# A change to a kernel

A Trainium2 kernel in raw Bass. Each change is traced through the code before it is run; then its result is given, and at the end why.

## The inputs

From the reference program:

~~~python
D_MODEL = 1024
BATCH = 1
SEQ = 512
DEPTH = 1
HEAD_DIM = 64
MIX_WIDTH = D_MODEL
N_GROUPS = 4
GROUP_WIDTH = MIX_WIDTH // N_GROUPS
HEADS_PER_GROUP = GROUP_WIDTH // HEAD_DIM
FOX_HEADS = HEADS_PER_GROUP
MOBA_HEADS = HEADS_PER_GROUP
SB_HEADS = HEADS_PER_GROUP
SWA_HEADS = HEADS_PER_GROUP
SWA_KV_HEADS = SWA_HEADS // 2
SWA_KV_WIDTH = SWA_KV_HEADS * HEAD_DIM
QUERY_BLOCK = 128
MOBA_BLOCK = 256
MOBA_TOPK = 3
MOBA_QUERY_CHUNK = 32
SWA_WINDOW = 128
NUM_BUCKETS = 32
REL_MAX_DISTANCE = 1024
RMS_EPS = 1e-6
FORGET_BIAS_INIT = 2.0
NEG_INF = -1e30
ATTN_SCALE = HEAD_DIM ** -0.5
SPLIT_SIZES = (
    GROUP_WIDTH, GROUP_WIDTH, GROUP_WIDTH, FOX_HEADS, GROUP_WIDTH,
    GROUP_WIDTH, GROUP_WIDTH, GROUP_WIDTH, GROUP_WIDTH,
    GROUP_WIDTH, GROUP_WIDTH, GROUP_WIDTH, GROUP_WIDTH,
    GROUP_WIDTH, SWA_KV_WIDTH, SWA_KV_WIDTH, GROUP_WIDTH,
)
IN_WIDTH = sum(SPLIT_SIZES)
N_NSA_HEADS = 8
N_KV_HEADS = 2
GQA_GROUP = N_NSA_HEADS // N_KV_HEADS
N_BRANCHES = 3
def setup_inputs(seed=0):
    out = dict(first_inputs(seed))
    for name, value in second_inputs(seed + 1).items():
        if name != "x":
            out[name + "_2"] = value
    return out
def setup_inputs(seed=0):
    import zlib
    import numpy as np
    out = dict(_drawn_inputs(seed))
    spreads = {}
    factors = {'norm_gain': 5.256,
     'b_forget': 5.201,
     'fox_qk_gain': 8.0,
     'moba_qk_gain': 8.0,
     'swa_qk_gain': 8.0,
     'sinks': 64.0,
     'rel_bias': 6.99,
     'cmp_pos_k_2': 64.0,
     'gmlp_ln_b_2': 200.0,
     'rel_bias_2': 39.853,
     'norm_mix_pre_2': 8.0,
     'norm_mix_post_2': 21.85,
     'norm_ffn_pre_2': 8.0,
     'norm_ffn_post_2': 25.487,
     'cmp_w1_k_2': 8.0,
     'cmp_w2_k_2': 8.0,
     'cmp_pos_v_2': 8.0,
     'cmp_w1_v_2': 7.229,
     'cmp_w2_v_2': 4.146,
     'gmlp_ln_g_2': 64.0,
     'gmlp_b_s_2': 53.232}
    for name, (base, spread) in spreads.items():
        noise = np.random.default_rng([zlib.crc32(name.encode()), seed]).standard_normal(out[name].shape)
        drawn = base * np.exp(spread * noise) if base else spread * noise
        out[name] = jnp.asarray(drawn.astype(out[name].dtype))
    for name, factor in factors.items():
        out[name] = (out[name] * factor).astype(out[name].dtype)
    return out
~~~

## The kernel

This version passes the check below. Parts that the changes do not touch are left out, as marked.

~~~python
from contextlib import ExitStack
import numpy as np
import concourse.bass as bass
from concourse import mybir
F32 = mybir.dt.float32
F32R = mybir.dt.float32r
BF16 = mybir.dt.bfloat16
ALU = mybir.AluOpType
ACT = mybir.ActivationFunctionType
AX = mybir.AxisListType
P = 128
SEQ = 512
D = 1024
NT = SEQ // P
KD = D // P
HD = 64
# ... lines 17 to 22 left out
NCMP = 31
# ... lines 24 to 80 left out
    for phase, chunks in (("in1", CHUNKS1), ("out1", W_OUT), ("in2", CHUNKS2), ("out2", W_OUT)):
        for c, cols in enumerate(chunks):
# ... lines 83 to 97 left out
def halves(phase):
    return HALVES.get(phase, (0, 1))
def k_tile(phase, n):
    return 4 * halves(phase)[n // 4] + n % 4
def make_timeline(first, n_slots):
    tl = []
# ... lines 104 to 106 left out
    def mm(phase, c, n, per=1):
# ... lines 108 to 116 left out
    queue = {n: [] for n in range(200)}
    def at(tick, *steps):
        queue[tick] += list(steps)
# ... lines 120 to 125 left out
        step = 2 if name == "fox" else 1
# ... lines 127 to 152 left out
        tl.extend(x for x in steps if order(x) <= 1)
# ... lines 154 to 157 left out
        tl.extend(x for x in steps if order(x) > 1)
        queue[tick] = []
    def out_product(phase, after, begun):
        hf = halves(phase)[1]
        for c in range(2):
            for n in range(KD):
# ... lines 164 to 171 left out
                if c == 0 and 1 <= n < 3:
                    for t in ((0,), (1, 2, 3))[n - 1]:
                        if after and t < 2:
                            tl.append(("gx", phase, t + 2, hf))
                        tl.append(("xt", phase, t, hf))
                if c == 1 and after:
                    if n == 3:
                        tl.extend(("gx", after, t, 0) for t in range(NT))
                    for t in {4: (0,), 5: (1, 2), 6: (3,)}.get(n, ()):
                        tl.append(("xt", after, t, 0))
            if phase == "out1" or c == 0:
                tl.append(("ev", phase, c))
# ... lines 184 to 209 stand in the diff
    for tick in range(64, 80):
        if 68 <= tick < 68 + begun:
            flush(tick, "out1", 0, tick - 68)
        else:
            flush(tick)
        if tick in (65, 66):
            for t in (2 * (tick - 65), 2 * (tick - 65) + 1):
                tl.append(("xt", "out1", t, 0))
    out_product("out1", "in2", begun)
# ... lines 219 to 305 left out
    for t in range(NT):
        tl.extend([("sq", "ffn", t), ("yf", t, 0), ("ms", "ffn", t), ("yf", t, 1), ("post", "ffn", t)])
    tl.insert(tl.index(("qa", "swa", 0)), ("zero", "swa"))
    return tl
def hybrid_two_block_kernel(nc, a, c, out):
    groups, first, n_slots = slots_and_groups()
    timeline = make_timeline(first, n_slots)
    nth, seen = {}, {}
    def kind(step):
        k = step[0]
# ... lines 316 to 325 stand in the diff
        def sem(name):
            return ctx.enter_context(nc.semaphore(name))
        BASE = 16512
        def at(name, kb, shape, dtype=F32):
            return nc.alloc_sbuf_tensor_at(name, [P] + shape, dtype, offset=BASE + int(kb * 1024))
        XT = at("XT", 0, [KD, 2, SEQ], F32R)
        WR = at("WR", 32, [RING, 2, 512], F32R)
        RAW = at("RAW", 56, [2, 4, 512])
        R1 = at("R1", 72, [NT, D])
        R2 = at("R2", 88, [NT, D])
# ... lines 336 to 341 left out
        gain = [at("gain0", 107.75, [D]), at("gain1", 111.75, [D])]
        sq = at("sq", 115.75, [512])
        st = at("st", 117.75, [456])
        ONES_AT = 117.75 + 456 / 256
        V_AT = int((139 - ONES_AT) * 256)
# ... lines 347 to 352 left out
        ones_up = at("ones_up", ONES_AT, [2 * (V_AT + NT * 896)])
        V1 = ones_up[:, V_AT:V_AT + NT * 896].rearrange("p (t n) -> p t n", t=NT)
# ... lines 355 to 358 left out
        QK1 = {"fox": qk_fox, "moba": qk_moba, "sb": qk_fox, "swa": qk_swa}
        bias_moba = at("bias_moba", 177, [4, 512])
        bias_swa = at("bias_swa", 185, [4, 256])
# ... lines 362 to 374 stand in the diff
        tab_parts = at("tab_parts", 117.75 + 560 / 256, [16], F32R)
        nat2 = at("nat2", 143, [NT, 512])
# ... lines 377 to 431 left out
        psum = ctx.enter_context(nc.psum_tensor("psum", [P, 8, 512], F32))
        MM = [psum[:, i, :] for i in range(4)]
        SC = [psum[:, 4, :], psum[:, 5, :]]
        TR = psum[:, 6, :]
        OB = psum[:, 7, :]
        XB = [psum[:, 4 + i, :] for i in range(4)]
        WINDOWS = psum[:, 6:8, :].rearrange("p b n -> p (b n)")
        SET = [[psum[:, i, :] for i in range(4)], [psum[:, 4 + i, :] for i in range(4)]]
        rows_d = nc.dram_tensor("rows_scratch", [20, 640], F32, kind="Internal").ap()
# ... lines 441 to 447 stand in the diff
        s_raw = [sem("raw_landed0"), sem("raw_landed1")]
        s_rows = sem("rows_stored")
# ... lines 450 to 470 left out
        gelu_done = sem("gelu_done")
        high_done = sem("qk_high_parts")
# ... lines 473 to 479 stand in the diff
        yga_done = sem("first_half_times_gains")
        yg_done = sem("second_half_times_gains")
# ... lines 482 to 491 left out
        xt_lo = sem("xt_lo")
# ... lines 493 to 512 left out
        tab_out = sem("tables_out")
        setup_dve = sem("setup_dve")
# ... lines 515 to 535 left out
        for step in timeline:
# ... lines 537 to 572 left out
        GROUP_AT = [0, 512, 1024]
# ... lines 574 to 609 left out
        for step in timeline:
# ... lines 611 to 613 left out
        for step in timeline:
# ... lines 615 to 662 left out
        def wait_bank(eng, phase, ch, t):
            if t < NT - 1:
                eng.wait_ge(bank_full, (NT - 1) * chunk_ends.index(("mm", phase, ch, KD - 1)) + t + 1)
# ... lines 666 to 669 left out
        def take_transposed(eng, step):
            _, name, h, g = step
# ... lines 672 to 675 left out
                same = prev[0] in HEADS and HEADS[prev[0]][0] is HEADS[name][0]
                eng.wait_ge(o_in, nth[("O", *prev, g) if same else last_o(prev)] + 1)
            dst, src = probT[:, GROUP_AT[g]:GROUP_AT[g] + w], TR[:, 0:w]
# ... lines 679 to 686 stand in the diff
            if step[0] == "xt":
                xt_before[step] = by_bank.get(xt_bank(step))
                by_bank[xt_bank(step)] = step
        def wait_rows(eng, phase, hf, count):
            eng.wait_ge(count, nth["xt", phase, 3, hf] + 1)
        o_heads = {}
        n_heads = 0
        for step in timeline:
# ... lines 695 to 700 left out
        def _(sp):
            def bcast(dst, src, n):
                return sp.dma_start(dst, src.rearrange("o n -> o n").broadcast_to([P, n]))
            x_v = a["x"].rearrange("o (t p) d -> p (o t) d", p=P)
            raw_count = [0, 0]
            def load_group(g):
                phase, chunk, n_part, s0, w = groups[g]
                part = n_part if phase == "down" else halves(phase)[n_part]
# ... lines 709 to 711 left out
                dst = RAW[:, g % 2, :, :]
                if phase == "down":
                    src = W[0, 256 * chunk:256 * chunk + 256, :].rearrange("(k p) (h n) -> p k h n", p=P, h=2)
                    sp.dma_start(dst.rearrange("p (k h) n -> p k h n", h=2), src).then_inc(s_raw[g % 2], 16)
                    raw_count[g % 2] += 16
# ... lines 717 to 722 stand in the diff
                    raw_count[g % 2] += 16
                    col += n
            def load_tables():
                sp.dma_start(tab1[0:32, :], a["rel_bias"]).then_inc(s_tab, 16)
                sp.dma_start(tab2[0:32, :], a["rel_bias_2"]).then_inc(s_tab, 16)
                for name, lo, n in (("hot_full", 0, 640), ("hot_band", 640, 384), ("hot_t5", 1024, 640)):
                    sp.dma_start(hots[0:33, lo:lo + n], c[name]).then_inc(s_tab, 16)
            def small_loads():
                sp.dma_start(tri_raw[:, 0:512], c["tri_ones"]).then_inc(s_const, 16)
                sp.dma_start(tri_raw[:, 512:640], c["suffix"]).then_inc(s_const, 16)
# ... lines 733 to 739 left out
                bcast(b_forget, a["b_forget"], 4).then_inc(s_const, 16)
                bcast(minus_sinks, a["sinks"], 4).then_inc(s_const, 16)
            def store_rows():
                sp.wait_ge(tab_out, 4)
                sp.dma_start(rows_d[0:4, 0:640], rows[0:4, 0:640]).then_inc(s_rows, 16)
                sp.dma_start(rows_d[4:8, 0:384], rows[4:8, 640:1024]).then_inc(s_rows, 16)
                sp.dma_start(rows_d[8:16, 0:640], rows[0:8, 1024:1664]).then_inc(s_rows, 16)
            def replicate_full(lo):
                for h in range(lo, lo + 4):
                    sp.dma_start(rep_d[h], rows_d[h:h + 1, :].broadcast_to([P, 640])).then_inc(s_rep, 16)
# ... lines 750 to 752 left out
            def replicate_band():
                for h in range(4):
                    sp.dma_start(repb_d[h], rows_d[4 + h:5 + h, 0:384].broadcast_to([P, 384])).then_inc(s_rep, 16)
# ... lines 756 to 774 left out
            def load_x_again():
                sp.wait_ge(sc_in, nth["S", "swa", 3, 1] + 1)
                sp.dma_start(x_again[:, :, :], x_v).then_inc(s_xa, 16)
            def load_w1(which):
                if which == "k":
                    wait_evacuated(sp, ("ev", "out1", 1))
# ... lines 781 to 795 left out
            def load_gmlp():
                sp.wait_ge(w_used, first["in2", 4] + KD)
                sp.dma_start(ws_nat[:, :, :], a["gmlp_w_s_2"].rearrange("o g t s -> t (o g) s")).then_inc(s_gm_in, 16)
                bcast(ln_g[:, :], a["gmlp_ln_g_2"], 512).then_inc(s_gm_in, 16)
                bcast(ln_b[:, :], a["gmlp_ln_b_2"], 512).then_inc(s_gm_in, 16)
            def spread_r():
                sp.wait_ge(r_ready, nth["ms", "gu"] + 1)
                sp.wait_ge(gx_done, nth["gx", "gu", 3, 1] + 1)
# ... lines 804 to 806 left out
                sp.dma_start(r_bc[:, :], r_d.broadcast_to([P, SEQ])).then_inc(rbc_done, 16)
            def load_gain(n, name, pre):
                if pre is not None:
                    sp.wait_ge(pre[0], pre[1])
                bcast(gain[n][:, :], a[name], D).then_inc(s_gain, 16)
            index = {(phase, chunk, part): g for g, (phase, chunk, part, _, _) in enumerate(groups)}
            before = {
                index["in1", 1, 0]: [small_loads],
                index["in1", 2, 0]: [store_rows],
                index["in1", 3, 0]: [replicate_moba],
                index["in1", 3, 1]: [load_bias_moba],
                index["in1", 4, 0]: [load_small2],
                index["in1", 4, 1]: [replicate_band],
# ... lines 820 to 826 stand in the diff
                                     lambda: load_gain(0, "norm_ffn_pre_2", (gx_done, nth["gx", "in2", 3, 1] + 1))],
# ... lines 828 to 842 stand in the diff
            for t in range(NT):
                for hf in range(2):
                    cols = slice(512 * hf, 512 * hf + 512)
                    sp.wait_ge(post_dve, 2 * t + hf + 1)
                    sp.dma_start(out_v[:, t, cols], R2[:, t, cols]).then_inc(s_out, 16)
# ... lines 848 to 851 left out
        def _(pe):
# ... lines 853 to 856 left out
            def distance_rows():
                pe.wait_ge(hots_rounded, 1)
                for n, (bank, table) in enumerate(((SC[0], tab1_parts), (SC[1], tab1_parts), (TR, tab_parts), (OB, tab_parts))):
                    lo, hi = (0, 512, 1024, 1536, 1664)[n:n + 2]
                    for x in range(2):
                        last = pe.matmul(bank[0:8, 0:hi - lo], table[0:33, 8 * x:8 * x + 8], hots_r[0:33, lo:hi],
                                         start=x == 0, stop=x == 1)
                    last.then_inc(tab_done, 1)
            def wait_tr(step):
                if nth[step]:
                    pe.wait_ge(tr_out, nth[step])
                else:
                    pe.wait_ge(tab_out, 3)
            def wait_sc(step):
                if nth[step] >= 2:
# ... lines 872 to 878 stand in the diff
                    if part == 0:
                        pe.wait_ge(hot_r, 1)
                        pe.wait_ge(tr_out, nth["T", "swa", 3, 1] + 1)
                        pe.wait_ge(o_out, o_total1)
                        pe.wait_ge(xt_lo, nth["xt", "out1", 3, 1] + 1)
# ... lines 884 to 889 left out
                elif what == "xt":
                    _, phase, t, hf = step
                    kind_, i = xt_bank(step)
                    bank = MM[i] if kind_ == "mm" else XB[i]
                    if xt_before[step]:
                        pe.wait_ge(xt_lo, nth[xt_before[step]] + 1)
# ... lines 896 to 901 stand in the diff
                            wait_evacuated(pe, ("ev", "in2", 4))
                            pe.wait_ge(sc_out, nth["gm", 3] + 1)
                        elif (phase, hf) == ("out1", 1):
                            pe.wait_ge(tr_out, nth["T", "swa", 3, 1] + 1)
                            pe.wait_ge(sc_out, nth["S", "swa", 3, 1] + 1)
                            pe.wait_ge(o_out, o_total1)
                        elif (phase, hf) == ("out2", 0):
                            pe.wait_ge(tr_out, seen["tr"])
                            pe.wait_ge(sc_out, seen["sc"])
                            pe.wait_ge(o_out, n_heads)
# ... lines 912 to 918 stand in the diff
                        last = pe.transpose(bank[:, P * q:P * q + P], src[:, P * k:P * k + P], ident[:, :])
                    last.then_inc(xt_in, 1)
                elif what in ("mm", "mq"):
                    _, phase, ch, n = step[:4]
                    s = first[phase, ch] + n
                    if phase == "down":
                        if DOWN_TILES - BY_ROWS["down", DOWN_TILES - 1] <= ch < DOWN_TILES - 1:
                            continue
# ... lines 927 to 950 left out
                        continue
                    by_rows = BY_ROWS.get((phase, ch), 1)
                    if KD - by_rows <= n < KD - 1:
                        continue
# ... lines 955 to 958 left out
                    elif ("mq", phase, ch, n, 1) in nth:
                        tiles = [0]
# ... lines 961 to 967 stand in the diff
                        if ch >= 2:
                            wait_evacuated(pe, ("ev", phase, ch - 2))
                    prev = ("ev", phase, ch - 1) if ch else {"in2": ("ev", "out1", 1)}.get(phase)
                    for t in tiles:
                        if n == 0 and prev and phase != "gu":
# ... lines 973 to 975 left out
                            pe.wait_ge(ev_act if who == "act" else ev_dve, done - len(mine) + mine.index(t) + 1)
# ... lines 977 to 991 left out
                elif what == "qt":
                    _, name, t = step
# ... lines 994 to 1027 left out
                elif what == "S":
                    _, name, h, g = step
# ... lines 1030 to 1049 left out
                elif what == "T":
                    _, name, h, g = step
# ... lines 1052 to 1058 left out
                elif what == "O":
                    _, name, h, g = step
# ... lines 1061 to 1082 left out
                elif what == "Z":
                    _, h, g = step
# ... lines 1085 to 1095 left out
                elif what == "F":
                    _, h, g = step
# ... lines 1098 to 1186 left out
        def _(act):
# ... lines 1188 to 1198 left out
                    group_of[s0 + q] = (g, q, w, raw_seen[g % 2])
            for step in timeline:
                what = step[0]
# ... lines 1202 to 1211 stand in the diff
                    if (phase, hf) == ("gu", 0):
                        wait_bank(act, "out2", 1, t)
                    elif t == 0 and phase != "in1":
                        p0, c0 = {"out1": ("in1", 7), "in2": ("out1", 1), "out2": ("in2", 4), "gu": ("out2", 1)}[phase]
                        act.wait_ge(w_used, first[p0, c0] + 4 * (halves(p0).index(hf) + 1))
                        if (phase, hf) == ("out2", 0):
# ... lines 1218 to 1220 left out
                    act.activation(XT[:, 4 * hf:4 * hf + 4, 0, P * t:P * t + P],
                                   (MM[i] if kind_ == "mm" else XB[i]).rearrange("p (q n) -> p q n", q=4), ACT.Copy).then_inc(xt_hi, 1)
                elif what == "qt" and step[1] in ("q", "slc", "win"):
                    _, name, t = step
# ... lines 1225 to 1237 left out
                elif what == "sqa":
                    t = step[1]
                    if t == 0:
                        wait_evacuated(act, ("ev", "out2", 0))
                        act.wait_ge(tr_in, seen["tr"])
                    act.activation(squares[:, t, :], R1[:, t, 0:512], ACT.Square, scale=D ** -0.5, accum_out=ss_a[:, t:t + 1]).then_inc(sqa_done, 1)
                elif what == "sq":
                    _, name, t = step
                    junk = (squares_gu if name == "gu" else prob)[:, t % 2, 0:D]
# ... lines 1247 to 1253 stand in the diff
                            act.wait_ge(tr_in, nth["T", "swa", 3, 1] + 1)
                            wait_evacuated(act, ("ev", "out1", 1))
                        act.activation(junk, R2[:, t, :], ACT.Square, accum_out=ss[:, t:t + 1]).then_inc(sq_done, 1)
                    elif name == "mix":
                        wait_bank(act, "out2", 1, t)
                        if t == 0:
                            act.wait_ge(sqa_done, NT)
                        act.activation(squares[:, t, :], MM[t], ACT.Square, scale=D ** -0.5, accum_out=ss[:, t:t + 1]).then_inc(sq_done, 1)
                    elif name == "gu":
# ... lines 1263 to 1265 left out
                        act.activation(junk, R2[:, t, :], ACT.Square, scale=D ** -0.5, accum_out=ms_x[:, t:t + 1]).then_inc(sq_done, 1)
                    else:
# ... lines 1268 to 1270 left out
                        act.activation(gated[:, 0, :], SET[0][t], ACT.Square, scale=D ** -0.5, accum_out=ss_a[:, t:t + 1]).then_inc(ffn_sq, 1)
                        act.wait_ge(down_rows, 2 * t + 2)
                        act.activation(gated[:, 1, :], SET[1][t], ACT.Square, scale=D ** -0.5, accum_out=ss[:, t:t + 1]).then_inc(ffn_sq, 1)
                elif what == "ycopy":
                    t = step[1]
                    act.wait_ge(yg_done, t + 1)
                    act.activation(R1[:, t, 512:D], MM[t], ACT.Copy).then_inc(y_copied, 1)
                elif what == "ev":
                    _, phase, ch = step
                    if phase == "gu":
# ... lines 1281 to 1283 left out
                        continue
                    if (phase, ch) in (("in1", 0), ("in2", 0)):
                        act.wait_ge(r_ready, nth["ms", phase, 0] + 1)
                    if (phase, ch) == ("in2", 0):
                        act.wait_ge(sq_done, nth["sq", "in2", 3] + 1)
                    if (phase, ch) == ("in1", 4):
                        act.wait_ge(tr_in, nth["qt", "moba", 3] + 1)
                    if (phase, ch) == ("in1", 2):
                        act.wait_ge(tr_in, nth["qt", "fox", 3] + 1)
# ... lines 1293 to 1300 stand in the diff
                    if (phase, ch) == ("in2", 3):
                        act.wait_ge(sc_in, nth["hidden", 1] + 1)
                        act.wait_ge(sc_out, nth["cmpkv",] + 1)
                    if (phase, ch) == ("out2", 0):
                        act.wait_ge(xt_in, nth["xt", "out2", 3, 0] + 1)
                    for t in range(NT):
                        if evac_engine(phase, ch, t) != "act":
                            continue
# ... lines 1309 to 1316 left out
                elif what == "S":
                    _, name, h, g = step
# ... lines 1319 to 1335 left out
                elif what == "F":
                    _, h, g = step
                    act.wait_ge(tr_out, nth[step] + 1)
                    if g == 0:
                        act.wait_ge(o_in, nth[last_o(("sb", h - 1) if h else ("moba", 3))] + 1)
# ... lines 1341 to 1379 left out
        def _(dve):
# ... lines 1381 to 1388 left out
            dve.memset(tab2[32:33, :], 1.0).then_inc(setup_dve, 1)
            dve.wait_ge(setup_dve, 1)
            dve.sem_inc(setup_dve, 1)
            def setup():
# ... lines 1393 to 1402 left out
                last.then_inc(setup_dve, 1)
                dve.wait_ge(setup_dve, 3)
            for step in timeline:
# ... lines 1406 to 1413 left out
                if what == "rows_out":
                    for n, bank in enumerate((SC[0], SC[1], TR, OB)):
                        lo, hi = (0, 512, 1024, 1536, 1664)[n:n + 2]
                        dve.wait_ge(tab_done, n + 1)
                        dve.tensor_scalar(rows[0:8, lo:hi], bank[0:8, 0:hi - lo], -1.0, None, ALU.mult).then_inc(tab_out, 1)
                if step == ("ev", "in1", 0):
                    setup()
                if step == ("gx", "in2", 0, 0):
# ... lines 1422 to 1434 stand in the diff
                            dve.wait_ge(gate_silu, NT * (hf + 1))
                            last_head = ("O", "moba", 3, 2) if hf == 0 else ("O", "swa", 3, 1)
                            dve.wait_ge(o_out, o_heads[last_head])
                        ins = dve.tensor_tensor(R2[:, t, cols], R2[:, t, cols], R1[:, t, cols], ALU.mult)
                    elif phase == "in2":
                        if t == 0:
                            wait_evacuated(dve, ("ev", "out1", hf))
                            dve.wait_ge(s_gain, 32)
                        ins = dve.tensor_tensor(R1[:, t, cols], R2[:, t, cols], gain[0][:, cols], ALU.mult)
                    else:
                        if hf == 0:
                            dve.wait_ge(r_ready, nth["ms", "mix", t] + 1)
# ... lines 1447 to 1452 left out
                    ins.then_inc(gx_done, 1)
                elif what == "ms":
                    name = step[1]
                    t = step[2] if len(step) > 2 else None
                    if name == "gu":
                        dve.wait_ge(sq_done, nth["sq", name, 3] + 1)
                        link(dve.tensor_scalar(ms_x, ms_x, EPS, None, ALU.add))
                        dve.tensor_scalar(eps_x, ms_x, EPS, None, ALU.mult).then_inc(ms_ready, 1)
                    elif name in ("in1", "in2"):
                        dve.wait_ge(sq_done, nth["sq", name, 3] + 1)
                        dve.tensor_scalar(ss, ss, 1.0 / D, EPS, ALU.mult, ALU.add).then_inc(ms_ready, 1)
                    else:
                        if name == "mix":
                            dve.wait_ge(sq_done, nth["sq", name, t] + 1)
# ... lines 1467 to 1472 left out
                elif what == "xg":
                    t = step[1]
                    if t == 0:
                        dve.wait_ge(s_gain, 48)
# ... lines 1477 to 1494 left out
                elif what == "yf":
                    _, t, hf = step
                    cols = slice(512 * hf, 512 * hf + 512)
                    if t == 0 and hf == 0:
                        dve.wait_ge(s_gain, 80)
# ... lines 1500 to 1503 left out
                elif what == "cmp_bias":
                    dve.wait_ge(cmp_in, 1)
                    link(dve.memset(cmp_bias[:, :, :, :], MASK))
                    for i in range(NT):
                        at_ = 16 * (24 - 8 * i)
                        w = WINDOWS[:, at_:at_ + 16 * NCMP].rearrange("p (n x h) -> p n x h", x=2, h=8)
                        dst = cmp_bias[:, i, :, 0:NCMP].rearrange("p h n -> p n h")
# ... lines 1511 to 1513 left out
                elif what == "xt":
                    _, phase, t, hf = step
# ... lines 1516 to 1518 left out
                    dve.tensor_tensor(XT[:, 4 * hf:4 * hf + 4, 1, P * t:P * t + P],
                                      (MM[i] if kind_ == "mm" else XB[i]).rearrange("p (q n) -> p q n", q=4), hi_part.bitcast(F32),
                                      ALU.subtract).then_inc(xt_lo, 1)
                elif what == "ev":
                    _, phase, ch = step
                    if phase == "gu":
# ... lines 1525 to 1533 left out
                            if ch == 0:
                                dve.wait_ge(tr_in, seen["tr"])
                            last = dve.tensor_tensor(actT[:, 2 * ch + m, :], SET[ch % 2][2 + m], gated[:, m, :], ALU.mult)
# ... lines 1537 to 1544 stand in the diff
                    if (phase, ch) == ("in1", 4):
                        dve.wait_ge(tr_in, nth["qt", "moba", 3] + 1)
                    if (phase, ch) == ("in1", 5):
# ... lines 1548 to 1553 left out
                    if (phase, ch) == ("out2", 0):
                        dve.wait_ge(xt_in, nth["xt", "out2", 3, 0] + 1)
                    if (phase, ch) in (("in1", 0), ("in2", 0)):
                        dve.wait_ge(r_ready, nth["ms", phase, 0] + 1)
                    if (phase, ch) == ("in2", 0):
                        dve.wait_ge(sq_done, nth["sq", "in2", 3] + 1)
                    for t in range(NT):
# ... lines 1561 to 1563 left out
                        if phase == "out1":
                            dve.wait_ge(s_xa, 16)
                            cols = slice(512 * ch, 512 * ch + 512)
                            dve.tensor_tensor(R2[:, t, cols], MM[t], x_again[:, t, cols], ALU.add).then_inc(ev_dve, 1)
# ... lines 1568 to 1571 left out
                elif what == "qa":
                    _, name, t = step
                    wait_evacuated(dve, ("ev", "in1", {"fox": 0, "moba": 2, "swa": 5}[name]))
# ... lines 1575 to 1577 left out
                elif what == "qb":
                    _, name, t = step
                    dve.wait_ge(r_ready, nth["qa", name, t] + 1)
                    v = qk_nat[:, t, :].rearrange("p (h d) -> p h d", d=HD)
                    dve.tensor_tensor(v, v, rr8.unsqueeze(2).broadcast_to([P, 8, HD]), ALU.mult).then_inc(qn_done, 1)
                elif what == "qt":
                    _, name, t = step
# ... lines 1585 to 1639 left out
                elif what == "S":
                    _, name, h, g = step
# ... lines 1642 to 1678 left out
                elif what == "O":
                    _, name, h, g = step
# ... lines 1681 to 1691 left out
                    if name in ("slc", "win"):
                        gc = 4 * (3 * h + (1 if name == "slc" else 2))
                        link(dve.tensor_tensor(ri[:, sl:sl + 4], ri[:, sl:sl + 4], gates[:, gc:gc + 4], ALU.mult))
                        for i in range(NT):
                            dst = R1[:, i, HD * h:HD * h + HD]
# ... lines 1697 to 1703 left out
                elif what == "Z":
                    _, h, g = step
# ... lines 1706 to 1729 left out
                elif what == "F":
                    _, h, g = step
# ... lines 1732 to 1741 left out
                elif what == "blocks":
                    dve.wait_ge(tr_out, nth["qt", "cmp", 3] + 1)
                    dve.wait_ge(s_small2, 16 * 8)
                    for v in range(2):
                        for g in range(2):
                            dve.memset(blocks[:, v, :, 32 * g + NCMP:32 * g + 32], 0.0)
                            src = cmpT[:, v, g, 0:480 + 32].rearrange("p (i u) -> p i u", u=16)
                            for hb in range(2):
                                s_ = src[:, hb:hb + NCMP, :].rearrange("p i (m e) -> p m i e", e=2)[:, :, :, 0]
                                dst = blocks[:, v, 8 * hb:8 * hb + 8, 32 * g:32 * g + NCMP]
# ... lines 1752 to 1834 left out
                elif what == "gm":
# ... lines 1836 to 1838 left out
                    for q in range(2):
                        g = 2 * u + q
                        dst = R1[:, :, 512 + HD * g:512 + HD * g + HD]
# ... lines 1842 to 1848 left out
                elif what == "sqa":
# ... lines 1850 to 1853 left out
                    dve.tensor_tensor(YG[:, t, 0:512], R1[:, t, 0:512], GG[:, 0:512], ALU.mult).then_inc(yga_done, 1)
                elif what == "post":
                    t = step[2]
                    dve.wait_ge(r_ready, nth["ms", "ffn", t] + 1)
                    for hf in range(2):
                        cols = slice(512 * hf, 512 * hf + 512)
# ... lines 1860 to 1862 left out
        def _(pool):
# ... lines 1864 to 1867 left out
            for step in timeline:
                what = step[0]
                if what == "split":
# ... lines 1871 to 1873 left out
                    pool.tensor_tensor(WR[:, s % RING, 1, 0:w], RAW[:, g % 2, q, 0:w], WR[:, s % RING, 0, 0:w].bitcast(F32),
                                       ALU.subtract).then_inc(w_lo, 1)
# ... lines 1876 to 1897 stand in the diff
                elif step == ("ms", "gu"):
                    src, dst, n = ms_x, rr_x, NT
                elif what == "ms":
                    src, dst, n = ss[:, step[2]:step[2] + 1], rr[:, step[2]:step[2] + 1], 1
                elif what == "gm_a":
                    src, dst, n = ss_g[:, step[1]:step[1] + 1], rr_g[:, step[1]:step[1] + 1], 1
                elif what == "qa":
                    src, dst, n = ms8, rr8, 8
# ... lines 1906 to 1908 left out
                pool.tensor_tensor(dst, src, half[:, 0:1].broadcast_to([P, n]) if n > 1 else half[:, 0:1], ALU.pow).then_inc(r_ready, 1)
# ... lines 1910 to 1931 left out
~~~

## The check

Each version is built for the chip and then run in the instruction-level simulator with its race detector on. The run must end, and the outputs must be finite and agree with the reference within bounds. A version can fail by a data race, a semaphore race, a deadlock, NaN or inf, wrong values, a read of memory that it has not written, or a refusal by the build. The simulator fills memory that was never written with NaN and refuses most reads of bytes that still belong to an earlier tile.

## Change 1, to the kernel above

~~~diff
--- before.py
+++ after.py
@@ -184,26 +184,32 @@
             if phase == "out2" and c == 0:
                 tl.append(("gains",))
                 tl.extend(("sqa", t) for t in range(NT))
+    tl.extend([("zero", "fox"), ("gain_row",)])
     tl.append(("gx", "in1", 0, 0))
-    tl.append(("gx", "in1", 0, 1))
     for t in range(NT):
-        for hf in range(2):
-            if t + 1 < NT:
-                tl.append(("gx", "in1", t + 1, hf))
-            tl.append(("xt", "in1", t, hf))
-        if t == 2:
-            for s in range(4):
-                tl.append(("split", s))
-    for t in range(NT):
-        tl.append(("sq", "in1", t))
-    tl.append(("ms", "in1", 0))
+        if t + 1 < NT:
+            tl.append(("gx", "in1", t + 1, 0))
+        tl.append(("xt", "in1", t, 0))
+    for s in range(4):
+        tl.append(("split", s))
+    tl.extend(("gx", "in1", t, 1) for t in range(2))
     for c in range(len(CHUNKS1)):
         for k in range(KD):
             flush(8 * c + k, "in1", c, k)
-            if (c, k) == (0, 2):
-                tl.extend([("hots",), ("rows",), ("rows_out",)])
-            if (c, k) in ((0, 5), (2, 2)):
-                tl.append(("zero", ("fox", "moba")[c // 2]))
+            if c == 0 and k in (1, 2):
+                for t in ((0, 1), (2, 3))[k - 1]:
+                    if t < 2:
+                        tl.append(("gx", "in1", t + 2, 1))
+                    tl.append(("xt", "in1", t, 1))
+            if (c, k) == (0, 3):
+                tl.extend(("sq", "in1", t) for t in range(NT))
+                tl.append(("ms", "in1", 0))
+            if (c, k) == (0, 4):
+                tl.append(("hots",))
+            if (c, k) == (0, 6):
+                tl.extend([("rows",), ("rows_out",)])
+            if (c, k) == (0, 7):
+                tl.append(("zero", "moba"))
             if 8 * c + k in (59, 60, 61, 62):
                 tl.append(("gx", "out1", 8 * c + k - 59, 0))
     begun = 1
@@ -316,10 +322,8 @@
         return {"S": "sc", "Z": "sc", "C": "sc", "CS": "sc", "hidden": "sc", "gm": "sc", "cmpkv": "sc",
                 "T": "tr", "F": "tr", "CT": "tr", "qt": "tr", "gm_w": "tr",
                 "OS": "o", "O": "o", "CO": "o", "qa": "ms", "gm_a": "ms"}.get(k, k)
-    def by_pool(step):
-        return step[1] == "in1" and step[3] == 1
     for step in timeline:
-        k_ = "gx_pool" if step[0] == "gx" and by_pool(step) else kind(step)
+        k_ = kind(step)
         nth[step] = seen.get(k_, 0)
         seen[k_] = nth[step] + 1
     with ExitStack() as ctx:
@@ -362,13 +366,14 @@
         fox_c = at("fox_c", 189, [4, 512])
         soft = at("soft", 189, [1280])
         soft_parts = at("soft_parts", 194, [2, 1280], F32R)
-        tri_raw = at("tri_raw", 168, [640])
+        tri_raw = at("tri_raw", 173.5, [640])
         x_again = at("x_again", 161, [NT, D])
-        hots = at("hots", 161, [1664])
+        hots = at("hots", 139, [1664])
         hot_cmp = at("hot_cmp", 179, [1024])
-        hots_r = at("hots_r", 170.5, [1664], F32R)
+        hots_r = at("hots_r", 145.5, [1664], F32R)
         tab1_parts = at("tab1_parts", 117.75 + 576 / 256, [16], F32R)
         rows = at("rows", 199, [1664])
+        gain_row = at("gain_row", 189, [D])
         stage = at("stage", 197.5, [384])
         V2 = ones_up[:, V_AT:V_AT + NT * 2 * P].rearrange("p (t x n) -> p t x n", t=NT, x=2)
         hot_parts = at("hot_parts", 183, [1024], F32R)
@@ -441,7 +446,8 @@
         rep_d = nc.dram_tensor("rep_scratch", [20, P, 640], F32, kind="Internal").ap()
         r_d = nc.dram_tensor("r_scratch", [1, SEQ], F32, kind="Internal").ap()
         repb_d = nc.dram_tensor("repb_scratch", [4, P, 384], F32, kind="Internal").ap()
-        s_x = [sem(f"x_landed{t}") for t in range(NT)]
+        s_x = [[sem(f"x_landed{t}_{hf}") for hf in range(2)] for t in range(NT)]
+        s_first = sem("first_two_weight_tiles_landed")
         s_gain = sem("gain_landed")
         s_const = sem("consts_landed")
         s_tab = sem("tables_landed")
@@ -473,7 +479,8 @@
         sq_done = sem("squares_summed")
         sqa_done = sem("first_squares_summed")
         gx_done = sem("rows_times_gain")
-        gx_pool = sem("rows_times_gain_by_pool")
+        gain_rows = sem("gain_row_in_psum")
+        gain_copied = sem("gain_row_copied")
         hot_r = sem("cmp_hots_copied")
         hots_rounded = sem("hots_and_tables_rounded")
         gains_done = sem("gains_multiplied")
@@ -679,8 +686,8 @@
             (eng.activation(dst, src, ACT.Copy) if eng is nc.scalar else eng.tensor_copy(dst, src)).then_inc(tr_out, 1)
         def xt_bank(step):
             _, phase, t, hf = step
-            if (phase, hf) in (("in1", 0), ("in1", 1), ("out1", 0), ("out2", 1)):
-                return ("mm", (2 * t + hf) % 4 if phase == "in1" else t)
+            if (phase, hf) in (("in1", 0), ("out1", 0), ("out2", 1)):
+                return ("mm", t)
             return ("xb", t % 2 if phase == "in2" else t)
         xt_before, by_bank = {}, {}
         for step in timeline:
@@ -717,6 +724,11 @@
                     return
                 kk = W[0, 512 * part:512 * part + 512, :].rearrange("(k p) n -> p k n", p=P)
                 cols = group_cols(phase, chunk) if phase != "gu" else [(256 * chunk, 256), (FF + 256 * chunk, 256)]
+                if g == 0:
+                    for half_, landed in ((slice(0, 2), s_first), (slice(2, 4), s_raw[0])):
+                        sp.dma_start(dst[:, half_, :], kk[:, half_, 0:512]).then_inc(landed, 16)
+                    raw_count[0] += 16
+                    return
                 col = 0
                 for start, n in cols:
                     sp.dma_start(dst[:, :, col:col + n], kk[:, :, start:start + n]).then_inc(s_raw[g % 2], 16)
@@ -820,7 +832,7 @@
                 index["in1", 5, 0]: [load_bias_swa],
                 index["in1", 5, 1]: [lambda: replicate_full(8)],
                 index["in1", 6, 1]: [lambda: replicate_full(12)],
-                index["out1", 0, 0]: [lambda: load_gain(0, "norm_mix_pre_2", (gx_pool, NT))],
+                index["out1", 0, 0]: [lambda: load_gain(0, "norm_mix_pre_2", (gx_done, nth["gx", "in1", 3, 1] + 1))],
                 index["out1", 1, 0]: [load_hot_cmp, load_x_again, load_bias2],
                 index["in2", 1, 0]: [lambda: load_w1("k")],
                 index["in2", 3, 0]: [lambda: load_w1("v"),
@@ -828,15 +840,21 @@
                 index["out2", 1, 0]: [load_gmlp, lambda: load_gain(1, "norm_mix_post_2", (o_in, nth["CO", 3] + 1))],
                 index["gu", 2, 0]: [spread_r, lambda: load_gain(1, "norm_ffn_post_2", (res_done, NT))],
             }
-            sp.dma_start(R1[:, 0, :], x_v[:, 0, :]).then_inc(s_x[0], 16)
+            def load_x(t, hf):
+                cols = slice(512 * hf, 512 * hf + 512)
+                sp.dma_start(R1[:, t, cols], x_v[:, t, cols]).then_inc(s_x[t][hf], 16)
+            sp.dma_start(gain_row[0:1, :], a["norm_gain"]).then_inc(s_gain, 16)
+            load_x(0, 0)
             sp.dma_start(ident[:, :], c["ident"]).then_inc(s_ident, 16)
-            bcast(gain[0][:, :], a["norm_gain"], D).then_inc(s_gain, 16)
             for t in range(1, NT):
-                sp.dma_start(R1[:, t, :], x_v[:, t, :]).then_inc(s_x[t], 16)
+                load_x(t, 0)
             for g in range(len(groups)):
                 for f in before.get(g, []):
                     f()
                 load_group(g)
+                if g == 0:
+                    for t in range(NT):
+                        load_x(t, 1)
                 if g == 1:
                     load_tables()
             out_v = out.rearrange("o (t p) d -> p (o t) d", p=P)
@@ -872,7 +890,14 @@
                     pe.wait_ge(sc_out, nth[step] - 1)
             for step in timeline:
                 what = step[0]
-                if what == "rows":
+                if what == "gain_row":
+                    pe.wait_ge(setup_dve, 1)
+                    pe.wait_ge(s_gain, 16)
+                    for hf in range(2):
+                        pe.matmul(XB[hf], ones_up[0:1, 0:1].broadcast_to([1, P]), gain_row[0:1, 512 * hf:512 * hf + 512],
+                                  start=True, stop=True).then_inc(gain_rows, 1)
+                elif what == "rows":
+                    pe.wait_ge(xt_lo, nth["xt", "in1", 3, 1] + 1)
                     distance_rows()
                 elif what == "windows":
                     part = step[1]
@@ -896,6 +921,8 @@
                     if t == 0:
                         if phase == "in1":
                             pe.wait_ge(s_ident, 16)
+                            if hf:
+                                pe.wait_ge(gain_copied, 2)
                         elif (phase, hf) == ("out1", 0):
                             wait_evacuated(pe, ("ev", "in1", 7))
                         elif (phase, hf) == ("out2", 1):
@@ -912,7 +939,7 @@
                     if phase == "out2":
                         src = R1[:, t, :]
                     else:
-                        pe.wait_ge(gx_pool if by_pool(step) else gx_done, nth["gx", phase, t, hf] + 1)
+                        pe.wait_ge(gx_done, nth["gx", phase, t, hf] + 1)
                         src = {"in1": R2, "out1": R2, "in2": R1, "gu": YG}[phase][:, t, :]
                     for q in range(4):
                         k = 4 * hf + q
@@ -961,7 +988,7 @@
                     if what == "mm":
                         pe.wait_ge(w_lo, s + 1)
                     if ch == 0 and n % 4 == 0 and what == "mm":
-                        wait_rows(pe, phase, 1 if phase == "in1" else halves(phase)[n // 4], xt_lo)
+                        wait_rows(pe, phase, halves(phase)[n // 4], xt_lo)
                     if phase == "gu" and n == 0:
                         if ch == 0:
                             pe.wait_ge(y_copied, NT)
@@ -1202,10 +1229,17 @@
                 if what == "split":
                     s = step[1]
                     g, q, w, landed = group_of[s]
-                    act.wait_ge(s_raw[g % 2], landed)
+                    if s < 2:
+                        act.wait_ge(s_first, 16)
+                    else:
+                        act.wait_ge(s_raw[g % 2], landed)
                     if s >= RING:
                         act.wait_ge(w_used, s - RING + 1)
                     act.activation(WR[:, s % RING, 0, 0:w], RAW[:, g % 2, q, 0:w], ACT.Copy).then_inc(w_hi, 1)
+                elif what == "gain_row":
+                    for hf in range(2):
+                        act.wait_ge(gain_rows, hf + 1)
+                        act.activation(gain[0][:, 512 * hf:512 * hf + 512], XB[hf], ACT.Copy).then_inc(gain_copied, 1)
                 elif what == "xt":
                     _, phase, t, hf = step
                     act.wait_ge(xt_in, nth[step] + 1)
@@ -1247,7 +1281,8 @@
                     if name in ("in1", "in2", "gu") and t >= 2:
                         act.wait_ge(sq_done, nth["sq", name, t - 2] + 1)
                     if name == "in1":
-                        act.wait_ge(s_x[t], 16)
+                        act.wait_ge(s_x[t][0], 16)
+                        act.wait_ge(s_x[t][1], 16)
                         act.activation(junk, R1[:, t, :], ACT.Square, accum_out=ss[:, t:t + 1]).then_inc(sq_done, 1)
                     elif name == "in2":
                         if t == 0:
@@ -1293,8 +1328,7 @@
                     if (phase, ch) == ("in1", 5):
                         act.wait_ge(tr_in, nth["qt", "sb", 3] + 1)
                     if (phase, ch) == ("in1", 6):
-                        act.wait_ge(gx_done, nth["gx", "in1", 3, 0] + 1)
-                        act.wait_ge(gx_pool, NT)
+                        act.wait_ge(gx_done, nth["gx", "in1", 3, 1] + 1)
                         act.wait_ge(sc_in, nth["S", "moba", 3, 2] + 1)
                     if (phase, ch) == ("in2", 2):
                         act.wait_ge(tr_in, nth["qt", "q", 3] + 1)
@@ -1422,13 +1456,13 @@
                     dve.wait_ge(s_cmp, 16)
                     dve.wait_ge(sc_in, nth["S", "swa", 3, 1] + 1)
                     dve.tensor_copy(hot_parts[0:33, :], hot_cmp[0:33, :]).then_inc(hot_r, 1)
-                if what == "gx" and not by_pool(step):
+                if what == "gx":
                     _, phase, t, hf = step
                     cols = slice(512 * hf, 512 * hf + 512)
                     if phase == "in1":
-                        dve.wait_ge(s_x[t], 16)
+                        dve.wait_ge(s_x[t][hf], 16)
                         if t == 0:
-                            dve.wait_ge(s_gain, 16)
+                            dve.wait_ge(gain_copied, hf + 1)
                         ins = dve.tensor_tensor(R2[:, t, cols], R1[:, t, cols], gain[0][:, cols], ALU.mult)
                     elif phase == "out1":
                         if t == 0:
@@ -1537,8 +1571,7 @@
                         last.then_inc(ev_dve, 1)
                         continue
                     if (phase, ch) == ("in1", 6):
-                        dve.wait_ge(gx_done, nth["gx", "in1", 3, 0] + 1)
-                        dve.wait_ge(gx_pool, NT)
+                        dve.wait_ge(gx_done, nth["gx", "in1", 3, 1] + 1)
                         dve.wait_ge(sc_in, nth["S", "moba", 3, 2] + 1)
                     if (phase, ch) == ("in1", 2):
                         dve.wait_ge(tr_in, nth["qt", "fox", 3] + 1)
@@ -1876,22 +1909,12 @@
                     continue
                 if what == "zero":
                     name = step[1]
-                    if name == "fox":
-                        pool.wait_ge(tab_out, 4)
-                        pool.wait_ge(setup_dve, 3)
-                    elif name == "moba":
-                        pool.wait_ge(gx_done, nth["gx", "in1", 3, 0] + 1)
+                    if name == "moba":
+                        pool.wait_ge(gx_done, nth["gx", "in1", 3, 1] + 1)
                         pool.wait_ge(sq_done, NT)
-                    else:
+                    elif name == "swa":
                         pool.wait_ge(sc_out, nth["S", "moba", 3, 2] + 1)
                     pool.memset(QK1[name][:, 0:4, :], 0.0).then_inc(zeroed, 1)
-                    continue
-                if what == "gx":
-                    if by_pool(step):
-                        _, phase, t, hf = step
-                        pool.wait_ge(s_x[t], 16)
-                        pool.wait_ge(s_gain, 16)
-                        pool.tensor_tensor(R2[:, t, 512:D], R1[:, t, 512:D], gain[0][:, 512:D], ALU.mult).then_inc(gx_pool, 1)
                     continue
                 if what == "ms" and step[1] in ("in1", "in2"):
                     src, dst, n = ss, rr, NT
~~~

### Trace

1. The diff, in order.
 - Timeline: `("zero","fox")` and `("gain_row",)` lead. Half 0 of in1 is transposed first, half 1 inside chunk 0 after k=1 and k=2. `sq`/`ms` move to k=3, `hots` to k=4, `rows`/`rows_out` to k=6, `("zero","moba")` to k=7.
 - `by_pool` and `gx_pool` go; every `gx` counts on `gx_done`.
 - `tri_raw` moves to 173.5, `hots` to 139, `hots_r` to 145.5; `gain_row` is new at 189.
 - `s_x` becomes 4x2; `s_first`, `gain_rows`, `gain_copied` are new.
 - `xt_bank`: in1 half 0 uses MM[t], half 1 uses XB[t].
 - Group 0 loads in two DMAs; x loads in halves; the gain broadcast becomes PE plus ACT.
 - Waits change in SP load_gain, PE rows/xt/mm, ACT split/sq/ev, DVE gx/ev, Pool zero.

2. Gain row. SP writes `gain_row[0:1,:]`, s_gain=16. PE waits `setup_dve` 1 and `s_gain` 16, then writes XB[0] and XB[1], banks 4 and 5, 512 fp32 columns each, exactly one bank, K=1, M=128, with start set. ACT waits `gain_rows` 1 then 2, reads a different bank from the one PE may be writing, and writes gain[0]. DVE waits `gain_copied` hf+1 at t=0 of each half. Operands are fp32 in SBUF for PE and PSUM for ACT, both legal. The multiplication by 1.0 returns the gain.

3. Are ones present in `ones_up[0:1,0:1]` when `setup_dve` reaches 1? The first increment is on `dve.memset(tab2[32:33, :], 1.0)`, after left-out lines 1381 to 1388. The memset of the ones lies either there or in `setup()`, whose lines are also left out and which runs only at `("ev","in1",0)`. The printed lines do not decide this; it remains a risk. The wait for 1 itself can be met only by the tab2 memset, since `sem_inc` follows DVE's own wait.

4. Does `gain_row` collide? 189 to 193 KiB overlaps `fox_c` and `soft`. `bias_swa` ends at 189, `stage` begins at 197.5, `rows` at 199. Later compute writers come behind gx, transposes and matmuls that depend on `gain_copied`, so the PE read is finished.

5. gx and x counts. Timeline gx numbers are 0..3 for half 0 and 4..7 for half 1. DVE waits `s_x[t][hf]` 16, writes R2, increments. PE for xt(t=2,hf=1) waits gx_done 7; the last waits 8. `load_gain(0,...)` waits 8 before overwriting gain[0], whose readers are exactly these eight. The second s_gain increment follows PE's wait for the first, and the total is still 32 at in2.

6. Banks. Half 0 writes MM[0..3], xt numbers 0..3. mm n=0 waits `wait_rows(..., halves(phase)[0])`: with the default (0,1), xt_lo 4, so all four MM banks are read out. Half 1 at t=0 waits `gain_copied` 2 before reusing bank 4, and t=1 follows on PE for bank 5. Banks 6 and 7 have no earlier user. ACT reads, DVE subtracts the high part after it. `rows` waits xt_lo 8 before writing SC[0], SC[1], TR, OB, which are banks 4 to 7; this order is essential and the wait is present.

7. Can mm use half 1 of XT before it is written? n=4 waits xt_lo 8. If BY_ROWS skipped n=4, the wait there would vanish; the table is left out. Yet `rows` at (0,6) makes PE wait for xt_lo 8 before n=7 is issued, which covers the deferred tiles.

8. Deadlock between engines in chunk 0? PE: mm 0, mm 1, xt 0 and 1, mm 2, xt 2 and 3, mm 3. DVE emits gx(0,1) and gx(1,1) before chunk 0, gx(2,1) before xt(0,1), gx(3,1) before xt(1,1). ACT's xt follows PE's. Each wait points to an earlier timeline step. SP reaches x half 1 after group 0 and tables after group 1 with no new wait. `store_rows` blocks before group 4, while rows need only groups 0 and 1 plus the tables. No cycle.

9. Group 0. Tiles 0,1 land under `s_first` 16, tiles 2,3 under s_raw[0] 16. ACT for s=0,1 waits s_first, for s=2,3 `landed`. `raw_seen` is left out; it fits if group_cols for chunk 0 is one run of 512, which is what `0:512` uses. Pool's subtraction sits behind the high part in the printed scheme, its wait unseen. Group 2's reuse of RAW[0] has its wait in left-out lines 709 to 711; split completion there also means s_first had been met.

10. Moved buffers. `hots` is 139 to 145.5, `hots_r` 145.5 to 152, both inside V1 (139 to 153). V1 is filled by evacuations after bank_full from PE, and chunk 0's closing matmul comes after `rows`, which had waited `hots_rounded`. PE finishes matmuls in program order, so the reads are done. `nat2` belongs to the second block. `tri_raw` is 173.5 to 176; `bias_moba` begins at 177 and the tri load is still before group 2.

11. `("zero","fox")` loses `tab_out` 4 and `setup_dve` 3. Those guarded the old `hots` and `tri_raw`, at 161 to 167.5 and 168 to 170.5. `qk_fox`'s address is left out; rows 0:4 would have to reach 173.5 to strike the new `tri_raw`. Starting at 161 with 2 KiB rows, they end at 169. The hots have gone from the range. zeroed still counts fox, moba, swa in order.

12. `("zero","moba")` at (0,7) waits gx_done 8 and sq_done 4. Does it also cover PE's transposes of R2? ACT's sq steps come after all eight ACT xt steps, each of which waited xt_in, so sq_done 4 implies the transposes ended. R1's DMA halves were awaited by sq through both `s_x[t]` semaphores.

13. ev(in1,0) needs r_ready of ms; ms runs at k=3, ahead of it. ev(in1,6) on ACT and DVE waits gx_done 8, replacing gx_done 4 and gx_pool 4, with no reader dropped.

14. Weighing: no printed line leads to a failure. The riskiest new access is PE reusing banks 4 to 7 for transposes and distance rows, closed by `pe.wait_ge(gain_copied, 2)` and the xt_lo wait in `rows`. The residue is the early read of `ones_up` and the unseen `qk_fox` address. The forecast is a pass.

Verdict before the run: it passes the check (chance of passing: 77 in 100).

### Result

The version passed the check.

## Why change 1 passed

A near version failed with a data race:

~~~text
RaceCondition: Single-core race (core 0)
WRITE(stage_88) without proper synchronization with prior op READ(gain_row_87) which is PE instruction #2, but this WRITE is only synchronized with PE instructions through #0. The current op is SDMA packets on HWDGE queue of SP (qSPDynamicHW) engines 0,1,2,3,4,5,6,7,8,9,10,11,12,13,14,15 (#20 on engine 0).
Prior Instruction I-409 :  PE Matmult out=[dt.float32@psum_set+2560:[[4096, 128], [1, 512]]] in=[dt.float32@gain_row_87_set+512:[[1024, 1], [1, 512]], dt.float32@ones_up_70_set:[[17136, 1], [0, 128]]] start_tensor_calc=True stop_tensor_calc=True tile_size=(32, 128) tile_position=(0, 0)  update:S[gain_row_in_psum]++1
[cut]
~~~

From that version to this one (the hunks that bear on the fault; 3 others are left out):

~~~diff
--- before.py
+++ after.py
@@ -365,12 +367,12 @@
         soft = at("soft", 189, [1280])
         soft_parts = at("soft_parts", 194, [2, 1280], F32R)
-        tri_raw = at("tri_raw", 168, [640])
+        tri_raw = at("tri_raw", 173.5, [640])
         x_again = at("x_again", 161, [NT, D])
-        hots = at("hots", 161, [1664])
+        hots = at("hots", 139, [1664])
         hot_cmp = at("hot_cmp", 179, [1024])
-        hots_r = at("hots_r", 170.5, [1664], F32R)
+        hots_r = at("hots_r", 145.5, [1664], F32R)
         tab1_parts = at("tab1_parts", 117.75 + 576 / 256, [16], F32R)
         rows = at("rows", 199, [1664])
-        gain_row = at("gain_row", 194, [D])
+        gain_row = at("gain_row", 189, [D])
         stage = at("stage", 197.5, [384])
         V2 = ones_up[:, V_AT:V_AT + NT * 2 * P].rearrange("p (t x n) -> p t x n", t=NT, x=2)
~~~

The place that could most easily have broken is the new staging row. `gain_row = at("gain_row", 189, [D])` occupies 4 KiB, from 189 to 193 KiB. `stage = at("stage", 197.5, [384])` occupies 197.5 to 199 KiB, so the two share no byte.

In the near version the row stood at 194 and ended at 198 KiB. It therefore shared 197.5 to 198 with `stage`. The message names the pair: PE's second gain matmul reads `gain_row_87` from element 512, which is 196 to 198 KiB there, and an SP-queue DMA writes `stage_88`. That DMA was ordered behind no PE instruction (`through #0`), so nothing held it back until matmul #2 had read. The rule comes from the message: a write over bytes that an earlier operation reads needs an order behind that read. Moving the row removes the overlap and adds no wait.

Its new bytes also lie under `fox_c` and `soft`, whose writers are mostly left out; the clean run reports no race there. The distance rows reuse PSUM banks 4 to 7 behind `pe.wait_ge(xt_lo, nth["xt", "in1", 3, 1] + 1)`, a count of 8, and the half 1 transposes wait for `gain_copied` 2. The near run does not test those waits.

On a chip. No chip run of this version is shown, and a pass in the simulator leaves that open.

The trace in hindsight. The forecast was right. Step 4 decided the address question: it set the row at 189 to 193 KiB and noted that `stage` begins at 197.5. It did not single this out, and step 14 ranked bank reuse as the greater risk. The recounts hold: `xt_lo` 4 and 8, `gx_done` 8, V1 from 139 to 153, `tri_raw` from 173.5 to 176.

Step 3 left the ones memset open, step 7 the BY_ROWS table, step 9 the Pool wait and RAW reuse; the pass settles them for the simulator. Step 11 assumed a start of 161 for `qk_fox`, which is not printed; the pass shows no conflict but not that address. The later writers in step 4 also rested on left-out lines.

To carry over. When a new buffer is placed at a fixed offset among aliased ones, compute its end in bytes and compare it with every neighbour, including those filled by early DMAs, and find what orders each overlapping write behind the last engine read.
